# A change to a kernel

A Trainium2 kernel in raw Bass for eight cores. Each change is traced through the code before it is run; then its result is given, and at the end why.

## The inputs

From the reference program:

~~~python
D_MODEL = 1024
BATCH = 8
SEQ = 2048
DEPTH = 1
DEC_BATCH = 128
DEC_SEQ = 1
D_MIX = D_MODEL
C_CONV = D_MIX // 2
CONV_WIDTH = 31
DN_HEADS = 4
DN_DK = (D_MIX - C_CONV) // DN_HEADS
DN_DV = DN_DK
DN_QK = DN_HEADS * DN_DK
DN_V = DN_HEADS * DN_DV
QKV_COLS = 2 * DN_QK + DN_V
SHORT_CONV = 4
DN_CHUNK = 64
N_MEM = 256
MEM_HEADS = 4
MEM_HD = D_MODEL // MEM_HEADS
D_FF = -(-8 * D_MODEL // (3 * 256)) * 256
O_GLU_A = 0
O_GLU_B = C_CONV
O_QKV = 2 * C_CONV
O_Z = O_QKV + QKV_COLS
O_BETA = O_Z + DN_V
O_DECAY = O_BETA + DN_HEADS
IN_COLS = O_DECAY + DN_HEADS
def setup_inputs(seed: int = 0) -> dict:
    key = jax.random.key(seed)
    ks = jax.random.split(key, 32)
    def nrm(k, shape, scale):
        return jax.random.normal(k, shape, jnp.float32) * scale
    def gain(k, shape):
        return 1.0 + 0.05 * jax.random.normal(k, shape, jnp.float32)
    dt = jnp.exp(jax.random.uniform(ks[10], (DEPTH, DN_HEADS), jnp.float32, math.log(1e-3), math.log(1e-1)))
    return {
        'x_prompt': nrm(ks[0], (BATCH, SEQ, D_MODEL), 1.0),
        'x_sample': nrm(ks[1], (DEC_BATCH, DEC_SEQ, D_MODEL), 1.0),
        'mem_prompt': nrm(ks[2], (BATCH, N_MEM, D_MODEL), 1.0),
        'cache_conv': nrm(ks[3], (DEPTH, DEC_BATCH, CONV_WIDTH - 1, C_CONV), 0.5),
        'state_short_conv': nrm(ks[4], (DEPTH, DEC_BATCH, SHORT_CONV - 1, QKV_COLS), 1.0),
        'state_delta': nrm(ks[5], (DEPTH, DEC_BATCH, DN_HEADS, DN_DK, DN_DV), 0.1),
        'cache_mem_k': nrm(ks[6], (DEPTH, DEC_BATCH, N_MEM, MEM_HEADS, MEM_HD), 1.0),
        'cache_mem_v': nrm(ks[7], (DEPTH, DEC_BATCH, N_MEM, MEM_HEADS, MEM_HD), 1.0),
        'norm_mix': gain(ks[8], (DEPTH, D_MODEL)),
        'w_in': nrm(ks[9], (DEPTH, D_MODEL, IN_COLS), D_MODEL ** -0.5),
        'conv_w': nrm(ks[11], (DEPTH, CONV_WIDTH, C_CONV), CONV_WIDTH ** -0.5),
        'conv_b': nrm(ks[12], (DEPTH, C_CONV), 0.02),
        'conv_ln_g': gain(ks[13], (DEPTH, C_CONV)),
        'conv_ln_b': nrm(ks[14], (DEPTH, C_CONV), 0.02),
        'sc_w': nrm(ks[15], (DEPTH, SHORT_CONV, QKV_COLS), SHORT_CONV ** -0.5),
        'a_log': jnp.log(jax.random.uniform(ks[16], (DEPTH, DN_HEADS), jnp.float32, 1.0, 16.0)),
        'dt_bias': dt + jnp.log(-jnp.expm1(-dt)),
        'dn_norm': gain(ks[17], (DEPTH, DN_DV)),
        'w_out': nrm(ks[18], (DEPTH, D_MIX, D_MODEL), D_MIX ** -0.5),
        'norm_mem_q': gain(ks[19], (DEPTH, D_MODEL)),
        'norm_mem_kv': gain(ks[20], (DEPTH, D_MODEL)),
        'w_mq': nrm(ks[21], (DEPTH, D_MODEL, MEM_HEADS * MEM_HD), D_MODEL ** -0.5),
        'w_mk': nrm(ks[22], (DEPTH, D_MODEL, MEM_HEADS * MEM_HD), D_MODEL ** -0.5),
        'w_mv': nrm(ks[23], (DEPTH, D_MODEL, MEM_HEADS * MEM_HD), D_MODEL ** -0.5),
        'w_mo': nrm(ks[24], (DEPTH, MEM_HEADS * MEM_HD, D_MODEL), (MEM_HEADS * MEM_HD) ** -0.5),
        'norm_ffn': gain(ks[25], (DEPTH, D_MODEL)),
        'w_gate': nrm(ks[26], (DEPTH, D_MODEL, D_FF), D_MODEL ** -0.5),
        'w_up': nrm(ks[27], (DEPTH, D_MODEL, D_FF), D_MODEL ** -0.5),
        'w_down': nrm(ks[28], (DEPTH, D_FF, D_MODEL), D_FF ** -0.5),
        'norm_f': gain(ks[29], (D_MODEL,)),
    }
~~~

## The kernel

This version passes the check below. Parts that the changes do not touch are left out, as marked.

~~~python
import numpy as np
import concourse.bass as bass
import concourse.mybir as mybir
from contextlib import ExitStack
from concourse.bass_utils import run_bass_kernel_spmd
F32 = mybir.dt.float32
BF16 = mybir.dt.bfloat16
AF = mybir.ActivationFunctionType
ALU = mybir.AluOpType
AX = mybir.AxisListType
T = 2048
NS = 16
TT = T + NS
NT = 16
D = 1024
# ... lines 16 to 38 left out
NCST = C_ID32 + 32
PC_CONVW, PC_CONVB, PC_LNG, PC_LNB, PC_SCW, PC_DN, PC_ALOG, PC_DTB, PC_W4 = 0, 124, 128, 132, 136, 184, 185, 186, 187
NPC = PC_W4 + 128
PR_GMIX, PR_GMQ, PR_GFFN, PR_GKV, PR_GF, PR_DN4, PR_ALOG, PR_DTB = 0, 1024, 2048, 3072, 4096, 5120, 5632, 5636
NPR = 5640
def make_params(inp):
    pc = np.zeros((128, NPC), np.float32)
    pc[:, PC_CONVW:PC_CONVW + 124] = inp["conv_w"][0].reshape(31, 4, 128).transpose(2, 1, 0).reshape(128, 124)
    pc[:, PC_CONVB:PC_CONVB + 4] = inp["conv_b"][0].reshape(4, 128).T
    pc[:, PC_LNG:PC_LNG + 4] = inp["conv_ln_g"][0].reshape(4, 128).T
    pc[:, PC_LNB:PC_LNB + 4] = inp["conv_ln_b"][0].reshape(4, 128).T
    pc[:, PC_SCW:PC_SCW + 48] = inp["sc_w"][0].reshape(4, 12, 128).transpose(2, 1, 0).reshape(128, 48)
    pc[:, PC_DN] = inp["dn_norm"][0]
    w32 = np.concatenate([inp["conv_w"][0], np.zeros((1, 512), np.float32)])
    pc[:, PC_W4:PC_W4 + 128] = w32.reshape(8, 4, 16, 32).transpose(1, 3, 2, 0).reshape(128, 128)
    pc[:4, PC_ALOG] = inp["a_log"][0]
    pc[:4, PC_DTB] = inp["dt_bias"][0]
    pr = np.zeros((128, NPR), np.float32)
    bc = lambda v: np.broadcast_to(np.asarray(v, np.float32).reshape(1, -1), (128, np.asarray(v).size))
    pr[:, PR_GMIX:PR_GMIX + 1024] = bc(inp["norm_mix"][0])
    pr[:, PR_GMQ:PR_GMQ + 1024] = bc(inp["norm_mem_q"][0])
    pr[:, PR_GFFN:PR_GFFN + 1024] = bc(inp["norm_ffn"][0])
    pr[:, PR_GKV:PR_GKV + 1024] = bc(inp["norm_mem_kv"][0])
    pr[:, PR_GF:PR_GF + 1024] = bc(inp["norm_f"])
    pr[:, PR_DN4:PR_DN4 + 512] = bc(np.tile(inp["dn_norm"][0], 4))
    pr[:, PR_ALOG:PR_ALOG + 4] = bc(inp["a_log"][0])
# ... lines 65 to 71 stand in the diff
class Counts:
    def __init__(self, table):
        self.table = table
        self.now = {}
        self.at = {}
    def up(self, name, by, step):
        self.now[name] = self.now.get(name, 0) + by
        self.at[(name,) + step] = self.now[name]
        return by
# ... lines 81 to 91 left out
    def wait_ge(self, name, value):
        if self.seen.get(name, 0) < value:
            self.seen[name] = value
            self.e.wait_ge(self.sems[name], value)
# ... lines 96 to 102 left out
    def t(self, shape, dt, name):
        nb = 2 if dt == BF16 else 4
        for s in shape[1:]:
            nb *= s
        nb = (nb + 63) // 64 * 64
        assert self.off + nb <= self.top, ("SBUF overflow", name, self.off, nb, self.top)
        self.n += 1
        h = self.nc.alloc_sbuf_tensor_at("%s_%s%d" % (name, self.tag, self.n), list(shape), dt, offset=self.off)
        self.off += nb
        return h
def build_nc():
    first = Counts(None)
    names = ["%s_%s" % (e, s) for e in ("pe", "act", "dve", "pool") for s in STAGES]
    program(bass.Bass("TRN2", target_bir_lowering=False), first, names + list(LOADS) + list(STORES) + ["bar"])
# ... lines 117 to 119 left out
def program(nc, C, names):
    def dr(name, shape, out=False):
        return nc.dram_tensor(name, list(shape), F32, kind="ExternalOutput" if out else "ExternalInput").ap()
    x_p = dr("x_p", [T, D]); x_s = dr("x_s", [NS, D]); mem = dr("mem", [256, D])
    cconv = dr("cconv", [NS * 30, 512]); ssc = dr("ssc", [NS * 3, 1536]); sdel = dr("sdel", [NS * 4, 128, 128])
    cmk = dr("cmk", [NS, 256, 1024]); cmv = dr("cmv", [NS, 256, 1024])
    w_in = dr("w_in", [D, 3080]); w_out = dr("w_out", [D, D]); w_mq = dr("w_mq", [D, D]); w_mk = dr("w_mk", [D, D])
    w_mv = dr("w_mv", [D, D]); w_mo = dr("w_mo", [D, D]); w_gate = dr("w_gate", [D, DFF]); w_up = dr("w_up", [D, DFF])
    w_down = dr("w_down", [DFF, D])
    cst_d = dr("cst", [128, NCST]); pc_d = dr("pc", [128, NPC]); pr_d = dr("pr", [128, NPR])
    gcd = nc.dram_tensor("gcd", [2, 64, 128], F32).ap()
    y_p = dr("y_p", [T, D], True); y_s = dr("y_s", [NS, D], True)
# ... lines 132 to 136 left out
    def up(name, *step):
        return sems[name], C.up(name, 1, step)
    def up16(name, *step):
        return sems[name], C.up(name, 16, step)
    def on(name, *step):
        return name, C.value(name, step)
    ps = [nc.alloc_psum_tensor("ps%d" % i, [128, 512], F32) for i in range(8)]
    psb = [p[:].bitcast(BF16) for p in ps]
    HS = [slice(h * 128, (h + 1) * 128) for h in range(4)]
    BLK = [(i * 512, 512) for i in range(4)] + [(T, NS)]
    BLKM = [(0, 512), (512, 512), (1024, 347), (1371, 347), (1718, 346)]
    BLKF = [(i * 413, 413) for i in range(4)] + [(1652, 412)]
    def rows(t):
        return 128 if t < NT else NS
    A = Alloc(nc, tag="m")
    cst = A.t([128, NCST], F32, "cst")
    pc = A.t([128, NPC], F32, "pc")
# ... lines 154 to 156 left out
    gam = A.t([128, 1024], F32, "gam")
    ident_f = cst[:, C_ID:C_ID + 128]
    Uf = cst[:, C_U:C_U + 128]
    SLf = cst[:, C_SL:C_SL + 128]
    onef = cst[:, C_ONE:C_ONE + 128]
    njunk = A.t([128, 1024], BF16, "njunk")
    nxn = [A.t([128, 1024], BF16, "nxn%d" % i) for i in range(3)]
    nrs = [A.t([128, 8], F32, "nrs%d" % i) for i in range(3)]
# ... lines 165 to 169 left out
    hT = Alloc(nc, offH, offC, "m").t([128, 8, TT], BF16, "hT")
    B = Alloc(nc, offH, offC, "u4")
    U4 = [B.t([128, 4, 1056], BF16, "U4%d" % i) for i in range(2)]
    cT = B.t([128, 4, T], BF16, "cT")
    B = Alloc(nc, offC, offC + 16640, "up")
    upad = [B.t([128, T + 32], BF16, "upad%d" % i) for i in range(4)]
    mT = gam[:].bitcast(BF16).rearrange("p (c n) -> p c n", c=8)
# ... lines 177 to 185 left out
    dn1 = A.t([128, 128], F32, "dn1")
    kdc = A.t([128, 64], F32, "kdc")
    egl = A.t([128, 64], F32, "egl")
    gck = A.t([128, 64], F32, "gck")
    gcp = A.t([128, 64], F32, "gcp")
    rnS = A.t([128, 2, 4, NS], F32, "rnS")
    bgall = A.t([128, 64], F32, "bgall")
# ... lines 193 to 198 stand in the diff
    B = Alloc(nc, mX, mXe, "b")
    xin = [B.t([128, 1024], F32, "xin%d" % i) for i in range(6)]
    prb = B.t([128, 16], F32, "prb")
    negA = B.t([4, 1], F32, "negA")
    gsum = B.t([128, NT, 4], F32, "gsum")
    gts = B.t([4, 2, NS], F32, "gts")
    us = B.t([128, 4, NS, 32], BF16, "us")
    sig = [B.t([128, 512], F32, "sig%d" % i) for i in range(2)]
    cvp = B.t([128, NS, 31], F32, "cvp")
    cvs = B.t([128, 4, NS], F32, "cvs")
    cc_in = B.t([120, 4, 512], F32, "ccin")
# ... lines 210 to 212 left out
    utail = B.t([128, 4, 32], F32, "utail")
    unew_s = B.t([128, 4, NS], F32, "unews")
    B = Alloc(nc, mX, mXe, "q")
    qT = B.t([128, 4, TT], BF16, "qT")
    kT = B.t([128, 4, TT], BF16, "kT")
# ... lines 218 to 239 left out
    ss_in = B.t([48, 1536], F32, "ssin")
# ... lines 241 to 294 left out
    qa = B.t([128, 8, TT], BF16, "qa")
# ... lines 296 to 299 left out
    aoT = Alloc(nc, offH, offC, "at").t([128, 8, TT], BF16, "aoT")
# ... lines 301 to 317 left out
    h3 = B.t([128, 8, TT], BF16, "h3")
# ... lines 319 to 323 left out
    aT = B.t([128, 11, TT], BF16, "aT")
    sgf = [B.t([128, 512], F32, "sgf%d" % i) for i in range(2)]
    def mm8(pe, out, lhs, rhs):
        for kc in range(7):
            pe.e.matmul(out, lhsT=lhs(kc), rhs=rhs(kc), start=(kc == 0), stop=False)
        return pe.e.matmul(out, lhsT=lhs(7), rhs=rhs(7), start=False, stop=True)
    def load_w(pool, dst, wd, r0, nk, c0, ncols, sem, step):
        for k in range(nk):
            pool.e.dma_start(out=dst[:, k, 0:ncols],
                             in_=wd[r0 + k * 128:r0 + (k + 1) * 128, c0:c0 + ncols]).then_inc(*up16(sem, *step))
    def barrier(e, k):
        e.e.drain().then_inc(*up("bar", k, e.name))
# ... lines 336 to 341 stand in the diff
            ready(act, i)
# ... lines 343 to 357 stand in the diff
            act.wait_ge(*on("pe_n", "tp", j))
            act.e.activation(out=dst(i), in_=psb[j % 2].rearrange("p (c n) -> p c n", c=8)[:, :, 0:n],
# ... lines 360 to 380 stand in the diff
        if 0 <= i < L and (j0 + i) % 2 == 1:
            j, n = j0 + i, ns[i]
            dve.wait_ge(*on("pe_n", "tp", j))
            if j == JM:
                dve.wait_ge(*on("dve_n", "xn", JM + 1))
            dve.e.tensor_copy(out=dst(i),
                              in_=psb[j % 2].rearrange("p (c n) -> p c n", c=8)[:, :, 0:n]).then_inc(
                *up("dve_n", "ev", j))
    def norm_pe(pe, j, n):
        pe.wait_ge(*on("dve_n", "xn", j))
        if j >= 2:
            pe.wait_ge(*on("act_n" if j % 2 == 0 else "dve_n", "ev", j - 2))
        for kc in range(8):
            ins = pe.e.transpose(out=psb[j % 2][:, kc * 128:kc * 128 + n],
                                 in_=nxn[j % 3][:n, kc * 128:(kc + 1) * 128], identity=idb[:n, :n])
        ins.then_inc(*up("pe_n", "tp", j))
    def normed(e, j):
        e.wait_ge(*on("act_n", "ev", j - j % 2))
        e.wait_ge(*on("dve_n", "ev", j - 1 + j % 2))
    J1, JM, J2, J3 = 0, 17, 19, 36
    N17 = [128] * 16 + [NS]
    def in_hT(i):
        return hT[:, :, i * 128:i * 128 + N17[i]]
    def by_gam(i):
        return gam
    N19 = N17 + [128, 128]
    def xin_src(i):
        return xin[i % 6][:N19[i], :]
    def xin_ready(e, i):
        e.wait_ge(*on("xin%d" % (i % 6), i))
        if e.name == "dve":
            e.wait_ge(*(on("gam", 0) if i < JM else on("gkv")))
    def in_hT_mT(i):
        return in_hT(i) if i < JM else mT[:, :, (i - JM) * 128:(i - JM + 1) * 128]
    def by_gam_gkv(i):
        return gam if i < JM else gkv
    def x_tile(t):
        return x_p[t * 128:(t + 1) * 128, :] if t < NT else x_s[:, :]
    def sp_start(sp):
        sp.e.dma_start(out=cst[:], in_=cst_d[:, :]).then_inc(*up16("cst"))
        sp.e.dma_start(out=pc[:], in_=pc_d[:, :]).then_inc(*up16("pc"))
        sp.e.dma_start(out=gam[:], in_=pr_d[:, PR_GMIX:PR_GMIX + 1024]).then_inc(*up16("gam", 0))
        sp.e.dma_start(out=gkv[:], in_=pr_d[:, PR_GKV:PR_GKV + 1024]).then_inc(*up16("gkv"))
        for t in range(19):
            if t >= 6:
# ... lines 426 to 434 stand in the diff
        dve.wait_ge(*on("cst"))
        dve.e.tensor_copy(out=idb[:], in_=cst[:, C_ID:C_ID + 128]).then_inc(*up("dve_c", "idb"))
        dve.e.tensor_copy(out=oneb[:], in_=cst[:, C_ONE:C_ONE + 128]).then_inc(*up("dve_c", "oneb"))
# ... lines 438 to 458 stand in the diff
        act.e.activation(out=prb[:, 8:12], in_=prb[:, 0:4], func=AF.Exp).then_inc(*up("act_g", "prb"))
        act.wait_ge(*on("pc"))
        act.e.activation(out=negA[:], in_=pc[0:4, PC_ALOG:PC_ALOG + 1], func=AF.Exp).then_inc(*up("act_g", "nega"))
        pv = ps[2][:, 0:128].rearrange("p (t c) -> p t c", c=8)
        act.wait_ge(*on("pe_g", "mm"))
        act.e.activation(out=btok[:], in_=pv[:, :, 0:4], func=AF.Exp, scale=-1.0).then_inc(*up("act_g", "bexp"))
        act.wait_ge(*on("dve_g", "add"))
        act.e.activation(out=gsum[:], in_=gsum[:], func=AF.Exp).then_inc(*up("act_g", "gexp"))
        act.wait_ge(*on("act_g", "gexp"))
        act.e.activation(out=gsum[:], in_=gsum[:], func=AF.Ln, bias=1.0).then_inc(*up("act_g", "gln"))
        act.wait_ge(*on("pe_g", "mms"))
        act.e.activation(out=gbS[:, 0, :], in_=ps[3][0:4, 0:NS], func=AF.Exp,
                         scale=-1.0).then_inc(*up("act_g", "sb"))
        act.e.activation(out=gts[:, 0, :], in_=ps[3][0:4, 16:16 + NS], func=AF.Exp,
                         bias=pc[0:4, PC_DTB:PC_DTB + 1]).then_inc(*up("act_g", "sg"))
        act.wait_ge(*on("act_g", "sg"))
        act.e.activation(out=gts[:, 1, :], in_=gts[:, 0, :], func=AF.Ln, bias=1.0).then_inc(*up("act_g", "sl"))
    def dve_gates(dve):
        pv = ps[2][:, 0:128].rearrange("p (t c) -> p t c", c=8)
        dve.wait_ge(*on("act_g", "prb"))
        dve.e.tensor_scalar(out=prb[:, 8:12], in0=prb[:, 8:12], scalar1=-1.0, scalar2=None,
                            op0=ALU.mult).then_inc(*up("dve_g", "prb"))
        dve.wait_ge(*on("act_g", "nega"))
        dve.e.tensor_scalar(out=negA[:], in0=negA[:], scalar1=-1.0, scalar2=None,
                            op0=ALU.mult).then_inc(*up("dve_g", "nega"))
        dve.wait_ge(*on("act_g", "bexp"))
        dve.e.tensor_scalar(out=btok[:], in0=btok[:], scalar1=1.0, scalar2=None,
                            op0=ALU.add).then_inc(*up("dve_g", "b1"))
        dve.e.tensor_tensor(out=gsum[:], in0=pv[:, :, 4:8],
                            in1=prb[:, 4:8].unsqueeze(1).to_broadcast([128, NT, 4]),
                            op=ALU.add).then_inc(*up("dve_g", "add"))
        dve.wait_ge(*on("dve_g", "b1"))
        dve.e.reciprocal(out=btok[:], in_=btok[:]).then_inc(*up("dve_g", "btok"))
        dve.wait_ge(*on("act_g", "gln"))
        dve.wait_ge(*on("dve_g", "prb"))
        dve.e.tensor_tensor(out=gtok[:], in0=gsum[:], in1=prb[:, 8:12].unsqueeze(1).to_broadcast([128, NT, 4]),
                            op=ALU.mult).then_inc(*up("dve_g", "gtok"))
        dve.wait_ge(*on("act_g", "sb"))
        dve.e.tensor_scalar(out=gbS[:, 0, :], in0=gbS[:, 0, :], scalar1=1.0, scalar2=None,
                            op0=ALU.add).then_inc(*up("dve_g", "sb1"))
        dve.wait_ge(*on("dve_g", "sb1"))
        dve.e.reciprocal(out=gbS[:, 0, :], in_=gbS[:, 0, :]).then_inc(*up("dve_g", "sb"))
# ... lines 501 to 517 stand in the diff
            for g4 in range(4):
# ... lines 519 to 589 stand in the diff
            dve.e.tensor_tensor(
                out=cvp[:], in0=us[:, c, :, 0:31],
                in1=pc[:, PC_CONVW + c * 31:PC_CONVW + c * 31 + 31].unsqueeze(1).to_broadcast([128, NS, 31]),
                op=ALU.mult).then_inc(*up("dve_u", "cvp", c))
            dve.wait_ge(*on("dve_u", "cvp", c))
            dve.e.tensor_reduce(out=cvs[:, c, :], in_=cvp[:], axis=AX.X, op=ALU.add).then_inc(*up("dve_u", "cvs", c))
            dve.wait_ge(*on("dve_u", "cvs", c))
            dve.e.tensor_scalar(out=cTs[:, c, :], in0=cvs[:, c, :], scalar1=pc[:, PC_CONVB + c:PC_CONVB + c + 1],
                                scalar2=None, op0=ALU.add).then_inc(*up("dve_u", "cTs", c))
    def sp_glu_stage(sp):
        sp.wait_ge(*on("act_u", "otl"))
        sp.e.dma_start(out=nconv_p[:, :], in_=otl[0:30, :]).then_inc(*up16("out"))
        sp.wait_ge(*on("act_u", "otl2"))
        sp.e.dma_start(out=nconv_s[:, 29, :], in_=otl2[:, :]).then_inc(*up16("out"))
    NQ = 60
    QSL = (2, 0, 1)
    def qi(i):
        ch, bi = i // 5, i % 5
        return ch // 4, ch % 4, ch, bi, BLK[bi][0], BLK[bi][1]
    def pe_q0(pe, i):
        grp, hh, ch, bi, t0, n = qi(i)
# ... lines 611 to 614 left out
        mm8(pe, ps[i % 2][:, 0:n], lambda kc: wsl[QSL[grp]][:, kc, hh * 128:(hh + 1) * 128],
            lambda kc: hT[:, kc, t0:t0 + n]).then_inc(*up("pe_q", "mm", i))
    def pe_q1(pe, i):
        grp, hh, ch, bi, t0, n = qi(i)
# ... lines 619 to 631 left out
    TRI = {i: n for n, i in enumerate(TRS)}
    def pe_q2(pe, i):
        grp, hh, ch, bi, t0, n = qi(i)
# ... lines 635 to 641 left out
        for tl in range(4):
            src = kT[:, hh, t0 + tl * 128:t0 + (tl + 1) * 128] if grp == 1 else vtmp[i % 2][:, HS[tl]]
            ins = pe.e.transpose(out=psb[5 + k % 2][:, HS[tl]], in_=src, identity=idb[:])
        ins.then_inc(*up("pe_q", "tr", i))
    def pe_q3(pe, i):
        grp, hh, ch, bi, t0, n = qi(i)
        if grp == 2:
            return
        pe.wait_ge(*on("dve_q", "sq", i))
# ... lines 651 to 660 left out
    def act_q0(act, i):
        grp, hh, ch, bi, t0, n = qi(i)
        if bi == 4:
            act.wait_ge(*on("pe_q", "mm", i))
            act.e.activation(out=pres[:, ch, :, 3:4], in_=ps[i % 2][:, 0:NS].unsqueeze(2),
                             func=AF.Copy).then_inc(*up("act_q", "psn", ch))
    def act_q1(act, i):
        grp, hh, ch, bi, t0, n = qi(i)
# ... lines 669 to 679 left out
    def act_q2(act, i):
        grp, hh, ch, bi, t0, n = qi(i)
# ... lines 682 to 684 left out
        act.e.activation(out=ktok[:, bi * 4:(bi + 1) * 4, hh * 128:(hh + 1) * 128],
                         in_=psb[5 + TRI[i] % 2][:, 0:512].rearrange("p (t d) -> p t d", t=4),
                         func=AF.Copy).then_inc(*up("act_q", "ktok", i))
    def dve_q0(dve, i):
        grp, hh, ch, bi, t0, n = qi(i)
# ... lines 690 to 718 left out
    def dve_q1(dve, i):
        grp, hh, ch, bi, t0, n = qi(i)
# ... lines 721 to 726 left out
        dve.e.tensor_tensor(out=sqb[i % 2][:, 0:n], in0=src, in1=src, op=ALU.mult).then_inc(*up("dve_q", "sq", i))
    def dve_q2(dve, i):
        grp, hh, ch, bi, t0, n = qi(i)
# ... lines 730 to 737 left out
    def pe_cum(pe):
        pe.wait_ge(*on("dve_g", "gtok"))
# ... lines 740 to 743 left out
        pe.e.matmul(ps[7][:, 256:320], lhsT=onef, rhs=gt, start=True, stop=True).then_inc(*up("pe_g", "cum"))
    def pe_cumT(pe):
        pe.wait_ge(*on("dve_g", "gcq"))
        pe.wait_ge(*on("act_g", "lnr"))
        pe.e.transpose(out=ps[4][0:64, 0:128], in_=gck[:], identity=ident_f)
        pe.e.transpose(out=ps[4][0:64, 128:256], in_=gcq[:], identity=ident_f).then_inc(*up("pe_g", "cumT"))
# ... lines 750 to 752 left out
    def act_cum(act):
# ... lines 754 to 763 left out
        act.e.activation(out=rnS[:, 0, :, :].rearrange("p h s -> p (h s)"), in_=ps[7][:, 0:64], func=AF.Ln,
                         scale=128.0, bias=128e-6).then_inc(*up("act_g", "rq"))
        act.e.activation(out=rnS[:, 1, :, :].rearrange("p h s -> p (h s)"), in_=ps[7][:, 64:128], func=AF.Ln,
                         bias=1e-6).then_inc(*up("act_g", "rk"))
# ... lines 768 to 783 left out
        dve.e.tensor_tensor(out=gcp[:], in0=lnb[:], in1=gcum[:], op=ALU.add).then_inc(*up("dve_g", "gb"))
# ... lines 785 to 791 left out
        sp.e.dma_start(out=dn1[:], in_=pr_d[:, PR_DN4:PR_DN4 + 128]).then_inc(*up16("dn1"))
        sp.wait_ge(*on("act_g", "gcT"))
        sp.e.dma_start(out=gcd.rearrange("a r c -> r a c"), in_=gcT[:].rearrange("r (a c) -> r a c", a=2)).then_inc(
            *up16("gcd"))
# ... lines 796 to 804 left out
        for step in range(NQ + 3):
# ... lines 806 to 834 left out
        for step in range(NQ + 3):
# ... lines 836 to 856 left out
        for step in range(NQ + 3):
# ... lines 858 to 870 left out
        sp.e.dma_start(out=ss_in[:, :], in_=ssc[:, :]).then_inc(*up16("ssin"))
        sp.e.dma_start(out=nsc_s[:, 0:2, :],
                       in_=ssc.rearrange("(s j) c -> s j c", j=3)[:, 1:3, :]).then_inc(*up16("out"))
        sp_cum(sp)
        sp.wait_ge(*on("act_q", "otp", 2))
        sp.e.dma_start(out=nsc_p[:, :], in_=otp[0:3, :]).then_inc(*up16("st_otp", 0))
        sp.wait_ge(*on("act_q", "otp2", 2))
        sp.e.dma_start(out=nsc_s[:, 2, :], in_=otp[:, :]).then_inc(*up16("st_otp", 1))
# ... lines 879 to 937 left out
    def pe_d(pe, t, f):
        s, tk = t % 2, toks(t)
        A, B = ps[2 * s], ps[2 * s + 1]
# ... lines 941 to 1037 left out
    def act_d(act, t, f):
        s = t % 2
        A = ps[2 * s]
# ... lines 1041 to 1068 left out
        elif f == 9:
            act.wait_ge(*on("pe_d", "O", t))
            act.e.activation(out=H24(TTm[t % 2][0:64, :])[:, :, 1, :],
                             in_=A[0:64, 0:256].rearrange("p (h n) -> p h n", h=4), func=AF.Copy,
                             scale=-1.0).then_inc(*up("act_d", "O", t))
# ... lines 1074 to 1104 left out
    def dve_d(dve, t, f):
        s = t % 2
        A, B = ps[2 * s], ps[2 * s + 1]
# ... lines 1108 to 1221 left out
        g, half = j // 2, j % 2
        c, bi = g // 4, g % 4
# ... lines 1224 to 1236 left out
    def act_cve(act, g):
        c, bi = g // 4, g % 4
        act.wait_ge(*on("pe_u", "conv", g))
        act.e.activation(out=cT[:, c, bi * 512:(bi + 1) * 512], in_=ps[6 + g % 2][:, :], func=AF.Identity,
                         bias=pc[:, PC_CONVB + c:PC_CONVB + c + 1]).then_inc(*up("act_u", "cT", g))
# ... lines 1242 to 1272 left out
    def act_ln(act, bi, p):
# ... lines 1274 to 1280 left out
        elif p == 4:
# ... lines 1282 to 1284 left out
            act.e.activation(out=lnv[:, 0:n], in_=lnv[:, 0:n], func=AF.Exp,
                             scale=-0.5).then_inc(*up("act_ln", "r", bi))
        elif p == 7:
            for c in range(4):
                act.wait_ge(*on("dve_ln", "nrm", bi * 4 + c))
                act.e.activation(out=ln_src(c, bi), in_=lnt[c][:, 0:n], func=AF.Silu,
                                 scale=pc[:, PC_LNG + c:PC_LNG + c + 1],
                                 bias=pc[:, PC_LNB + c:PC_LNB + c + 1]).then_inc(*up("act_ln", "c", bi * 4 + c))
# ... lines 1293 to 1336 left out
        wd, od, half = KVL[li]
# ... lines 1338 to 1398 left out
        od, half = KVL[li][1:]
        sp.wait_ge(*on("act_kv", "e", v))
        sp.e.dma_start(out=od[i * 128:(i + 1) * 128, half * 512:(half + 1) * 512],
                       in_=mo_f[i][:]).then_inc(*up16("st_mo%d" % i, li * 2 + i))
# ... lines 1403 to 1415 left out
        sp.e.dma_start(out=S0[s % 2][:],
                       in_=sdel[s * 4:(s + 1) * 4, :, :].rearrange("h d e -> d h e")).then_inc(
            *up16("S0_%d" % (s % 2), k))
    def sp_dstore(sp, s):
        sp.wait_ge(*on("dve_ds", "Sn", s))
        sp.e.dma_start(out=ndel_s[s * 4:(s + 1) * 4, :, :].rearrange("h d e -> d h e"),
                       in_=Sn[s % 2][:]).then_inc(*up16("st_sn%d" % (s % 2), s))
# ... lines 1423 to 1567 left out
        for bi in range(5):
# ... lines 1569 to 1607 left out
        for i, step in enumerate(main):
# ... lines 1609 to 1678 left out
        sp.e.dma_start(out=gam[:], in_=pr_d[:, PR_GMQ:PR_GMQ + 1024]).then_inc(*up16("gam", 2))
# ... lines 1680 to 1711 left out
        for step in range(NT + 4):
# ... lines 1713 to 1724 left out
        for step in range(NT + 4):
            norm_act(act, J2, x1_src, N17, x1_ready, in_h2, step, (0, 1, 3))
    def dve_out(dve):
        for step in range(NT + 4):
# ... lines 1729 to 1741 left out
    def h2_block(kc, bi):
        t0, n = BLKM[bi]
# ... lines 1744 to 1754 left out
    def act_mq(act):
        for c in range(8):
            for bi, (t0, n) in enumerate(BLKM):
                g = c * 5 + bi
                act.wait_ge(*on("pe_mq", "qa", g))
                act.e.activation(out=qa[:, c, t0:t0 + n], in_=ps[g % 2][:, 0:n], func=AF.Copy,
                                 scale=1.0 / 16).then_inc(*up("act_mq", "qa", g))
# ... lines 1762 to 1789 left out
    def act_at1(act, t):
# ... lines 1791 to 1794 left out
        for h in range(4):
            ins = act.e.activation(out=ex[p][:, h * 256:(h + 1) * 256],
                                   in_=ps[2 * p + h // 2][:, (h % 2) * 256:(h % 2) * 256 + 256], func=AF.Exp,
                                   bias=msm[p][:, 3:4], accum_out=msm[p][:, 4 + h:5 + h])
# ... lines 1799 to 1803 left out
        dve.e.reciprocal(out=m[:, 8:12], in_=m[:, 4:8]).then_inc(*up("dve_at", "rc", t))
# ... lines 1805 to 1847 left out
        for step in range(NT + 3):
# ... lines 1849 to 1855 left out
        for step in range(1, NT + 3):
# ... lines 1857 to 1865 left out
        for step in range(NT + 3):
# ... lines 1867 to 1944 left out
        for half in range(2):
            ins = act.e.activation(out=oall[:, half * 512:(half + 1) * 512], in_=ps[half][0:64, :], func=AF.Copy)
        ins.then_inc(*up("act_as", "oall"))
    def dve_sattn(dve):
# ... lines 1949 to 1968 left out
        dve.e.reciprocal(out=smm[:, 3:4], in_=smm[:, 2:3]).then_inc(*up("dve_as", "rc"))
        dve.wait_ge(*on("dve_as", "rc"))
# ... lines 1971 to 1980 left out
    def x2_ready(e, i):
        if e.name == "act":
            e.wait_ge(*on("dve_mo", "x1", i))
        else:
            e.wait_ge(*on("gam", 3))
    def in_h3(i):
        return h3[:, :, i * 128:i * 128 + N17[i]]
    def pe_mo(pe):
        pe.wait_ge(*on("wmo", 1))
        for step in range(NT + 4):
# ... lines 1991 to 1996 left out
            for half in range(2):
                mm8(pe, ps[(t % 3) * 2 + 2 + half][:n, :], lambda kc: aoT[:, kc, c0:c0 + n],
                    lambda kc: wmo[half][:, kc, :]).then_inc(*up("pe_mo", "mm", t, half))
# ... lines 2000 to 2002 left out
        for step in range(NT + 4):
            norm_act(act, J3, x1_src, N17, x2_ready, in_h3, step, (0, 1, 3))
    def dve_mo(dve):
        for step in range(NT + 4):
# ... lines 2007 to 2022 left out
    def sp_ffn(sp):
        sp.e.dma_start(out=gam[:], in_=pr_d[:, PR_GFFN:PR_GFFN + 1024]).then_inc(*up16("gam", 3))
        sp.wait_ge(*on("dve_n", "xn", J3 + 16))
        sp.e.dma_start(out=gam[:], in_=pr_d[:, PR_GF:PR_GF + 1024]).then_inc(*up16("gam", 4))
        for t in range(NT + 1):
            sp.wait_ge(*on("dve_f", "y", t))
            dst = y_p[t * 128:(t + 1) * 128, :] if t < NT else y_s[:, :]
            sp.e.dma_start(out=dst, in_=x1[:rows(t), t, :]).then_inc(*up16("st_y", t))
# ... lines 2031 to 2037 left out
    def pool_ffn(pool):
        pool_gu(pool, 0)
        for idx, (fh, gi) in enumerate(GU):
            if idx + 1 < len(GU):
                pool_gu(pool, idx + 1)
            if gi == 2 or gi == 4:
# ... lines 2044 to 2046 left out
                load_w(pool, wdn[half], w_down, fh * 1408, 11, half * 512, 512, "wdn%d" % half, (fh,))
    def pe_ffn(pe):
        normed(pe, J3 + 16)
        pe.wait_ge(*on("dve_mo", "x1", NT))
        for fh in range(2):
            for gi in range(6):
# ... lines 2053 to 2055 left out
                for cc in range(2 if gi < 5 else 1):
                    for bi, (t0, n) in enumerate(BLKF):
                        q = FQI[(fh, gi, cc, bi)]
# ... lines 2059 to 2063 left out
                        mm8(pe, ps[bg][:, 0:n], lambda kc: wg[sl][:, kc, cc * 128:(cc + 1) * 128],
                            lambda kc: h3[:, kc, t0:t0 + n])
                        mm8(pe, ps[bu][:, 0:n], lambda kc: wu[sl][:, kc, cc * 128:(cc + 1) * 128],
                            lambda kc: h3[:, kc, t0:t0 + n]).then_inc(*up("pe_f", "gu", q))
# ... lines 2068 to 2078 left out
    def act_ffn(act):
        for q, (fh, gi, cc, bi) in enumerate(FQ):
# ... lines 2081 to 2084 left out
            act.e.activation(out=sgf[q % 2][:, 0:n], in_=ps[(q % 4) * 2][:, 0:n],
                             func=AF.Silu).then_inc(*up("act_f", "sg", q))
        for t in range(NT + 1):
            n = rows(t)
            act.wait_ge(*on("dve_f", "x", FDI[(1, 1, t)]))
            act.wait_ge(*on("act_f", "sq", t - 1) if t >= 1 else on("act_n", "sq", J3 + 16))
            if t >= 2:
                act.wait_ge(*on("dve_f", "y", t - 2))
            act.e.activation(out=njunk[:n, :], in_=x1[:n, t, :], func=AF.Square,
                             accum_out=fs[t % 2][:n, 0:1]).then_inc(*up("act_f", "sq", t))
            act.wait_ge(*on("dve_f", "ms", t))
            act.e.activation(out=fs[t % 2][:n, 2:3], in_=fs[t % 2][:n, 1:2],
                             func=AF.Sqrt).then_inc(*up("act_f", "sd", t))
    def dve_ffn(dve):
        for fh in range(2):
            if fh == 1:
                dve.wait_ge(*on("pe_f", "dn", FDI[(0, 1, 16)]))
            for q, (qfh, gi, cc, bi) in enumerate(FQ):
                if qfh != fh:
                    continue
                t0, n = BLKF[bi]
                dve.wait_ge(*on("act_f", "sg", q))
                dve.e.tensor_tensor(out=aT[:, gi * 2 + cc, t0:t0 + n], in0=ps[(q % 4) * 2 + 1][:, 0:n],
                                    in1=sgf[q % 2][:, 0:n], op=ALU.mult).then_inc(*up("dve_f", "a", q))
            for half in range(2):
                hs = slice(half * 512, (half + 1) * 512)
                for t in range(17):
# ... lines 2112 to 2115 left out
                    dve.e.tensor_tensor(out=x1[:n, t, hs], in0=ps[r % 8][:n, :], in1=x1[:n, t, hs],
                                        op=ALU.add).then_inc(*up("dve_f", "x", r))
# ... lines 2118 to 2120 left out
    def dve_fnorm(dve, t):
        n, f = rows(t), fs[t % 2]
        if t == 0:
            dve.wait_ge(*on("gam", 4))
        dve.wait_ge(*on("act_f", "sq", t))
        dve.e.tensor_scalar(out=f[:n, 1:2], in0=f[:n, 0:1], scalar1=1.0 / 1024, scalar2=1e-6, op0=ALU.mult,
                            op1=ALU.add).then_inc(*up("dve_f", "ms", t))
        dve.wait_ge(*on("act_f", "sd", t))
        dve.e.reciprocal(out=f[:n, 3:4], in_=f[:n, 2:3]).then_inc(*up("dve_f", "rc", t))
        dve.wait_ge(*on("dve_f", "rc", t))
        dve.e.scalar_tensor_tensor(out=x1[:n, t, :], in0=x1[:n, t, :], scalar=f[:n, 3:4], in1=gam[:n, :],
                                   op0=ALU.mult, op1=ALU.mult).then_inc(*up("dve_f", "y", t))
# ... lines 2133 to 2142 stand in the diff
        barrier(pe, 1)
        for step in WEAVE:
            pe_step(pe, *step)
        barrier(pe, 2)
        pe_out(pe)
        pe_mq(pe)
        pe_attn(pe)
        barrier(pe, 3)
        pe_sattn(pe)
        barrier(pe, 4)
        pe_mo(pe)
# ... lines 2154 to 2163 stand in the diff
        barrier(act, 1)
        for step in WEAVE:
            act_step(act, *step)
        barrier(act, 2)
        act_out(act)
        act_mq(act)
        act_attn(act)
        barrier(act, 3)
        act_sattn(act)
        barrier(act, 4)
        act_mo(act)
        act_ffn(act)
# ... lines 2176 to 2185 stand in the diff
        dve.e.memset(Sst[:], 0.0).then_inc(*up("dve_d", "S0"))
        dve.e.memset(Sb[0][:], 0.0).then_inc(*up("dve_d", "Sb0"))
        for i in range(2):
            dve.e.memset(H24(TTm[i][64:128, :])[:, :, 0, :], 0.0).then_inc(*up("dve_d", "TT0"))
        for step in WEAVE:
            dve_step(dve, *step)
# ... lines 2192 to 2206 left out
        for step in WEAVE:
# ... lines 2208 to 2219 left out
    def sp_program(e):
        sp = Eng(e, "sp", sems)
# ... lines 2222 to 2228 left out
        for step in WEAVE:
            sp_step(sp, *step)
        sp.wait_ge(*on("dve_d", "S", NT - 1))
        sp.e.dma_start(out=ndel_p.rearrange("h d e -> d h e"), in_=H4(Sst[:])).then_inc(*up16("out"))
# ... lines 2233 to 2251 left out
def kernel(**inputs):
# ... lines 2253 to 2256 left out
    cst = make_consts()
    pc, pr = make_params(inp)
    f = lambda a: np.ascontiguousarray(a, dtype=np.float32)
    shared = {
        "w_in": f(inp["w_in"][0]), "w_out": f(inp["w_out"][0]), "w_mq": f(inp["w_mq"][0]), "w_mk": f(inp["w_mk"][0]),
        "w_mv": f(inp["w_mv"][0]), "w_mo": f(inp["w_mo"][0]), "w_gate": f(inp["w_gate"][0]),
        "w_up": f(inp["w_up"][0]), "w_down": f(inp["w_down"][0]), "cst": cst, "pc": pc, "pr": pr,
# ... lines 2264 to 2292 left out
~~~

## The check

Each version is built for the chip and then run in the instruction-level simulator with its race detector on. The run must end, and the outputs must be finite and agree with the reference within bounds. A version can fail by a data race, a semaphore race, a deadlock, NaN or inf, wrong values, a read of memory that it has not written, or a refusal by the build. The simulator fills memory that was never written with NaN and refuses most reads of bytes that still belong to an earlier tile.

## Change 1, to the kernel above

~~~diff
--- before.py
+++ after.py
@@ -65,7 +65,7 @@
     pr[:, PR_DTB:PR_DTB + 4] = bc(inp["dt_bias"][0])
     return pc, pr
 STAGES = ("c", "n", "g", "u", "ln", "q", "z", "d", "ds", "o", "kv", "mq", "at", "as", "mo", "f")
-LOADS = ("sh0", "sh1", "cst", "pc", "gam", "xin0", "xin1", "xin2", "xin3", "xin4", "xin5", "w0", "w1", "w2", "prb", "cc", "ssin", "dn1", "gcd", "R0", "R1", "S0_0", "S0_1",
+LOADS = ("sh0", "sh1", "cst", "pc", "gam", "xin0", "xin1", "xin2", "xin3", "xin4", "xin5", "w0", "w1", "w2", "wga", "prb", "cc", "ssin", "dn1", "gcd", "R0", "R1", "S0_0", "S0_1",
          "wo", "xr0", "xr1", "gkv", "wk0", "wk1", "wq", "KV0", "KV1", "KV2", "KV3", "KV4", "KV5", "wmo",
          "gu0", "gu1", "wdn0", "wdn1")
 STORES = ("out", "st_sn0", "st_sn1", "st_mo0", "st_mo1", "st_y", "st_otp")
@@ -193,6 +193,7 @@
     cTs = A.t([128, 4, NS], BF16, "cTs")
     dTs = A.t([128, 4, NS], BF16, "dTs")
     id32b = A.t([128, 32], BF16, "id32b")
+    wga = A.t([128, 8, 8], BF16, "wga")
     m_w = A.off
     wsl = [A.t([128, 8, 512], BF16, "wsl%d" % i) for i in range(3)]
     A1 = A
@@ -336,6 +337,14 @@
         e.wait_ge("bar", 5 * (k + 1))
     def norm_act(act, j0, src, ns, ready, dst, step, lags=(0, 1, 2)):
         L = len(ns)
+        ir = step - lags[1]
+        if 0 <= ir < L:
+            j, n = j0 + ir, ns[ir]
+            act.wait_ge(*on("act_n", "sq", j))
+            if j >= 3:
+                act.wait_ge(*on("dve_n", "xn", j - 3))
+            act.e.activation(out=nrs[j % 3][:n, 1:2], in_=nrs[j % 3][:n, 0:1], func=AF.Ln, scale=1.0 / 1024,
+                             bias=1e-6).then_inc(*up("act_n", "ln", j))
         i = step - lags[0]
         if 0 <= i < L:
             j, n = j0 + i, ns[i]
@@ -343,15 +352,14 @@
             if j >= 1:
                 act.wait_ge(*on("act_n", "sq", j - 1))
             if j >= 3:
-                act.wait_ge(*on("dve_n", "xn", j - 3))
+                act.wait_ge(*on("act_n", "ln", j - 3))
             act.e.activation(out=njunk[:n, :], in_=src(i), func=AF.Square,
                              accum_out=nrs[j % 3][:n, 0:1]).then_inc(*up("act_n", "sq", j))
-        i = step - lags[1]
-        if 0 <= i < L:
-            j, n = j0 + i, ns[i]
-            act.wait_ge(*on("dve_n", "ms", j))
-            act.e.activation(out=nrs[j % 3][:n, 2:3], in_=nrs[j % 3][:n, 1:2],
-                             func=AF.Sqrt).then_inc(*up("act_n", "sd", j))
+        if 0 <= ir < L:
+            j, n = j0 + ir, ns[ir]
+            act.wait_ge(*on("act_n", "ln", j))
+            act.e.activation(out=nrs[j % 3][:n, 3:4], in_=nrs[j % 3][:n, 1:2], func=AF.Exp,
+                             scale=-0.5).then_inc(*up("act_n", "rc", j))
         i = step - lags[2]
         if 0 <= i < L and (j0 + i) % 2 == 0:
             j, n = j0 + i, ns[i]
@@ -360,21 +368,13 @@
                              func=AF.Copy).then_inc(*up("act_n", "ev", j))
     def norm_dve(dve, j0, src, ns, ready, dst, gain, step, lags=(0, 1, 2)):
         L = len(ns)
-        i = step - lags[0]
-        if 0 <= i < L:
-            j, n = j0 + i, ns[i]
-            dve.wait_ge(*on("act_n", "sq", j))
-            dve.e.tensor_scalar(out=nrs[j % 3][:n, 1:2], in0=nrs[j % 3][:n, 0:1], scalar1=1.0 / 1024, scalar2=1e-6,
-                                op0=ALU.mult, op1=ALU.add).then_inc(*up("dve_n", "ms", j))
         i = step - lags[1]
         if 0 <= i < L:
             j, n = j0 + i, ns[i]
-            dve.wait_ge(*on("act_n", "sd", j))
-            dve.e.reciprocal(out=nrs[j % 3][:n, 3:4], in_=nrs[j % 3][:n, 2:3]).then_inc(*up("dve_n", "rc", j))
             if j >= 3:
                 dve.wait_ge(*on("pe_n", "tp", j - 3))
             ready(dve, i)
-            dve.wait_ge(*on("dve_n", "rc", j))
+            dve.wait_ge(*on("act_n", "rc", j))
             dve.e.scalar_tensor_tensor(out=nxn[j % 3][:n, :], in0=src(i), scalar=nrs[j % 3][:n, 3:4],
                                        in1=gain(i)[:n, :], op0=ALU.mult, op1=ALU.mult).then_inc(*up("dve_n", "xn", j))
         i = step - lags[2]
@@ -426,9 +426,10 @@
                 sp.wait_ge(*on("dve_n", "xn", t - 6))
             src = x_tile(t) if t < JM else mem[(t - JM) * 128:(t - JM + 1) * 128, :]
             sp.e.dma_start(out=xin[t % 6][:N19[t], :], in_=src).then_inc(*up16("xin%d" % (t % 6), t))
-        sp.e.dma_start(out=prb[:, 0:8], in_=pr_d[:, PR_ALOG:PR_ALOG + 8]).then_inc(*up16("prb"))
-        for g4 in range(4):
-            sp.e.dma_start(out=cc_in[:, g4, :], in_=cconv[g4 * 120:(g4 + 1) * 120, :]).then_inc(*up16("cc"))
+            if t == 7:
+                sp.e.dma_start(out=prb[:, 0:8], in_=pr_d[:, PR_ALOG:PR_ALOG + 8]).then_inc(*up16("prb"))
+                for g4 in range(4):
+                    sp.e.dma_start(out=cc_in[:, g4, :], in_=cconv[g4 * 120:(g4 + 1) * 120, :]).then_inc(*up16("cc"))
         sp.e.dma_start(out=nconv_s[:, 0:29, :],
                        in_=cconv.rearrange("(s j) c -> s j c", j=30)[:, 1:30, :]).then_inc(*up16("out"))
     def dve_consts(dve):
@@ -438,21 +439,21 @@
         dve.e.tensor_scalar(out=onesc[:], in0=cst[:, C_ONE:C_ONE + 128], scalar1=1.0 / 512, scalar2=None,
                             op0=ALU.mult).then_inc(*up("dve_c", "onesc"))
     def pool_start(pool):
-        load_w(pool, wsl[2], w_in, 0, 8, 3072, 8, "w2", ("g",))
         load_w(pool, wsl[0], w_in, 0, 8, 0, 512, "w0", ("ua",))
         load_w(pool, wsl[1], w_in, 0, 8, 512, 512, "w1", ("ub",))
-        pool.wait_ge(*on("pe_g", "mms"))
+        load_w(pool, wga, w_in, 0, 8, 3072, 8, "wga", ())
         load_w(pool, wsl[2], w_in, 0, 8, 1024, 512, "w2", ("q",))
     def pe_gates(pe):
-        pe.wait_ge(*on("w2", "g"))
+        pe.wait_ge(*on("wga"))
         normed(pe, J1 + 16)
+        pe.wait_ge(*on("dve_u", "u", NU - 1))
         for t in range(NT):
             ins = mm8(pe, ps[2][:, t * 8:t * 8 + 8], lambda kc: hT[:, kc, t * 128:(t + 1) * 128],
-                      lambda kc: wsl[2][:, kc, 0:8])
+                      lambda kc: wga[:, kc, :])
         ins.then_inc(*up("pe_g", "mm"))
         for half in range(2):
             ins = mm8(pe, ps[3][0:4, half * 16:half * 16 + NS],
-                      lambda kc: wsl[2][:, kc, half * 4:half * 4 + 4], lambda kc: hT[:, kc, T:TT])
+                      lambda kc: wga[:, kc, half * 4:half * 4 + 4], lambda kc: hT[:, kc, T:TT])
         ins.then_inc(*up("pe_g", "mms"))
     def act_gates(act):
         act.wait_ge(*on("prb"))
@@ -501,17 +502,10 @@
         dve.wait_ge(*on("act_g", "sl"))
         dve.e.tensor_scalar(out=gbS[:, 1, :], in0=gts[:, 1, :], scalar1=negA[:, 0:1], scalar2=None,
                             op0=ALU.mult).then_inc(*up("dve_g", "sg"))
-    def pe_glu(pe, c):
-        for bi, (t0, n) in enumerate(BLK):
-            g = c * 5 + bi
-            ba, bb = (g % 2) * 2, (g % 2) * 2 + 1
-            if g >= 2:
-                pe.wait_ge(*on("dve_u", "u", g - 2))
-            mm8(pe, ps[ba][:, 0:n], lambda kc: wsl[0][:, kc, c * 128:(c + 1) * 128],
-                lambda kc: hT[:, kc, t0:t0 + n])
-            mm8(pe, ps[bb][:, 0:n], lambda kc: wsl[1][:, kc, c * 128:(c + 1) * 128],
-                lambda kc: hT[:, kc, t0:t0 + n]).then_inc(*up("pe_u", "glu", g))
-    def pe_glu_stage(pe):
+    def glu_unit(g):
+        bi, c = g // 4, g % 4
+        return bi, c, BLK[bi][0], BLK[bi][1], 2 + (g % 2) * 2
+    def pe_cc(pe):
         pe.wait_ge(*on("cc"))
         pe.wait_ge(*on("cst"))
         for c in range(4):
@@ -519,71 +513,98 @@
                 k = c * 4 + g4
                 if k >= 2:
                     pe.wait_ge(*on("act_u", "cc", k - 2))
-                pe.e.transpose(out=ps[4 + k % 2][:, 0:120], in_=cc_in[:, g4, c * 128:(c + 1) * 128],
+                pe.e.transpose(out=ps[6 + k % 2][:, 0:120], in_=cc_in[:, g4, c * 128:(c + 1) * 128],
                                identity=ident_f[0:120, 0:120]).then_inc(*up("pe_u", "cc", k))
-        pe.wait_ge(*on("w0", "ua"))
-        pe.wait_ge(*on("w1", "ub"))
-        pe.wait_ge(*on("act_g", "sg"))
-        pe.wait_ge(*on("dve_g", "add"))
-        for c in range(4):
-            pe_glu(pe, c)
-        pe.wait_ge(*on("dve_u", "u", 18))
+    def pe_glu(pe, g):
+        bi, c, t0, n, b = glu_unit(g)
+        if g == 0:
+            pe.wait_ge(*on("w0", "ua"))
+            pe.wait_ge(*on("w1", "ub"))
+        normed(pe, min(bi * 4 + 3, 16))
+        if g >= 2:
+            pe.wait_ge(*on("dve_u", "u", g - 2))
+        mm8(pe, ps[b][:, 0:n], lambda kc: wsl[0][:, kc, c * 128:(c + 1) * 128], lambda kc: hT[:, kc, t0:t0 + n])
+        mm8(pe, ps[b + 1][:, 0:n], lambda kc: wsl[1][:, kc, c * 128:(c + 1) * 128],
+            lambda kc: hT[:, kc, t0:t0 + n]).then_inc(*up("pe_u", "glu", g))
+    def act_glu(act, g):
+        bi, c, t0, n, b = glu_unit(g)
+        act.wait_ge(*on("pe_u", "glu", g))
+        if g >= 2:
+            act.wait_ge(*on("dve_u", "u", g - 2))
+        act.e.activation(out=sig[g % 2][:, 0:n], in_=ps[b + 1][:, 0:n], func=AF.Exp, scale=-1.0).then_inc(
+            *up("act_u", "sig", g))
+    def dve_glu(dve, g):
+        bi, c, t0, n, b = glu_unit(g)
+        dve.wait_ge(*on("act_u", "sig", g))
+        dve.e.tensor_scalar(out=sig[g % 2][:, 0:n], in0=sig[g % 2][:, 0:n], scalar1=1.0, scalar2=None,
+                            op0=ALU.add).then_inc(*up("dve_u", "sig1", g))
+        dve.wait_ge(*on("dve_u", "sig1", g))
+        dve.e.reciprocal(out=sig[g % 2][:, 0:n], in_=sig[g % 2][:, 0:n]).then_inc(*up("dve_u", "sigr", g))
+        dve.wait_ge(*on("dve_u", "sigr", g))
+        if bi < 4:
+            ins = dve.e.tensor_tensor(out=upad[c][:, 30 + t0:30 + t0 + 512], in0=ps[b][:, 0:512],
+                                      in1=sig[g % 2][:, 0:512], op=ALU.mult)
+            if bi == 3:
+                ins.then_inc(*up("dve_u", "utail", c))
+                ins = dve.e.tensor_tensor(out=utail[:, c, 0:30], in0=ps[b][:, 482:512], in1=sig[g % 2][:, 482:512],
+                                          op=ALU.mult)
+        else:
+            ins = dve.e.tensor_tensor(out=unew_s[:, c, :], in0=ps[b][:, 0:NS], in1=sig[g % 2][:, 0:NS], op=ALU.mult)
+        ins.then_inc(*up("dve_u", "u", g))
+    NU = 20
+    LAGU = 6
+    def pe_front(pe):
+        for step in range(NU + LAGU):
+            if 0 <= step - 2 < 19:
+                norm_pe(pe, J1 + step - 2, N19[step - 2])
+            if step == 10:
+                pe_cc(pe)
+            if 0 <= step - LAGU < NU:
+                pe_glu(pe, step - LAGU)
+        pe_gates(pe)
+        pe.wait_ge(*on("dve_u", "u", NU - 1))
+        pe.wait_ge(*on("act_u", "cc", 15))
         for c in range(4):
             ins = pe.e.transpose(out=ps[4][0:30, c * 128:(c + 1) * 128], in_=utail[:, c, 0:30], identity=ident_f)
         ins.then_inc(*up("pe_u", "otl"))
-        pe.wait_ge(*on("dve_u", "u", 19))
         for c in range(4):
             ins = pe.e.transpose(out=ps[5][0:NS, c * 128:(c + 1) * 128], in_=unew_s[:, c, :], identity=ident_f)
         ins.then_inc(*up("pe_u", "otl2"))
-    def act_glu(act, c):
-        for bi, (t0, n) in enumerate(BLK):
-            g = c * 5 + bi
-            act.wait_ge(*on("pe_u", "glu", g))
-            if g >= 2:
-                act.wait_ge(*on("dve_u", "u", g - 2))
-            act.e.activation(out=sig[g % 2][:, 0:n], in_=ps[(g % 2) * 2 + 1][:, 0:n],
-                             func=AF.Sigmoid).then_inc(*up("act_u", "sig", g))
-        act.wait_ge(*on("dve_u", "u", c * 5 + 4))
-        act.e.activation(out=us[:, c, :, 30:31], in_=unew_s[:, c, :].unsqueeze(2),
-                         func=AF.Copy).then_inc(*up("act_u", "us", c))
-    def act_glu_stage(act):
+    def act_front(act):
+        for step in range(NU + LAGU):
+            norm_act(act, J1, xin_src, N19, xin_ready, in_hT_mT, step)
+            if step == 10:
+                for c in range(4):
+                    for g4 in range(4):
+                        k = c * 4 + g4
+                        act.wait_ge(*on("pe_u", "cc", k))
+                        act.e.activation(out=us[:, c, g4 * 4:(g4 + 1) * 4, 0:30],
+                                         in_=ps[6 + k % 2][:, 0:120].rearrange("p (s j) -> p s j", j=30),
+                                         func=AF.Copy).then_inc(*up("act_u", "cc", k))
+            if 0 <= step - LAGU < NU:
+                act_glu(act, step - LAGU)
+        act.wait_ge(*on("dve_u", "u", NU - 1))
         for c in range(4):
-            for g4 in range(4):
-                k = c * 4 + g4
-                act.wait_ge(*on("pe_u", "cc", k))
-                act.e.activation(out=us[:, c, g4 * 4:(g4 + 1) * 4, 0:30],
-                                 in_=ps[4 + k % 2][:, 0:120].rearrange("p (s j) -> p s j", j=30),
-                                 func=AF.Copy).then_inc(*up("act_u", "cc", k))
-        act.wait_ge(*on("pc"))
-        for c in range(4):
-            act_glu(act, c)
+            act.e.activation(out=us[:, c, :, 30:31], in_=unew_s[:, c, :].unsqueeze(2),
+                             func=AF.Copy).then_inc(*up("act_u", "us", c))
+        act_gates(act)
         act.wait_ge(*on("pe_u", "otl"))
         act.e.activation(out=otl[0:30, :], in_=ps[4][0:30, :], func=AF.Copy).then_inc(*up("act_u", "otl"))
         act.wait_ge(*on("pe_u", "otl2"))
         act.e.activation(out=otl2[:, :], in_=ps[5][0:NS, :], func=AF.Copy).then_inc(*up("act_u", "otl2"))
-    def dve_glu_stage(dve):
+    def dve_front(dve):
         for c in range(4):
             dve.e.memset(upad[c][:, 0:30], 0.0).then_inc(*up("dve_u", "pad"))
             dve.e.memset(upad[c][:, 30 + T:32 + T], 0.0).then_inc(*up("dve_u", "pad"))
         dve.wait_ge(*on("pc"))
         dve.wait_ge(*on("cst"))
         dve.e.tensor_copy(out=id32b[:], in_=cst[:, C_ID32:C_ID32 + 32]).then_inc(*up("dve_u", "id32"))
+        for step in range(NU + LAGU):
+            norm_dve(dve, J1, xin_src, N19, xin_ready, in_hT_mT, by_gam_gkv, step)
+            if 0 <= step - LAGU < NU:
+                dve_glu(dve, step - LAGU)
+        dve_gates(dve)
         for c in range(4):
-            for bi, (t0, n) in enumerate(BLK):
-                g = c * 5 + bi
-                ba = (g % 2) * 2
-                dve.wait_ge(*on("act_u", "sig", g))
-                if bi < 4:
-                    ins = dve.e.tensor_tensor(out=upad[c][:, 30 + t0:30 + t0 + 512], in0=ps[ba][:, 0:512],
-                                              in1=sig[g % 2][:, 0:512], op=ALU.mult)
-                    if bi == 3:
-                        ins.then_inc(*up("dve_u", "utail", c))
-                        ins = dve.e.tensor_tensor(out=utail[:, c, 0:30], in0=ps[ba][:, 482:512],
-                                                  in1=sig[g % 2][:, 482:512], op=ALU.mult)
-                else:
-                    ins = dve.e.tensor_tensor(out=unew_s[:, c, :], in0=ps[ba][:, 0:NS], in1=sig[g % 2][:, 0:NS],
-                                              op=ALU.mult)
-                ins.then_inc(*up("dve_u", "u", g))
             dve.wait_ge(*on("act_u", "us", c))
             if c >= 1:
                 dve.wait_ge(*on("dve_u", "cvs", c - 1))
@@ -2133,10 +2154,7 @@
     def pe_program(e):
         pe = Eng(e, "pe", sems)
         pe.wait_ge(*on("dve_c", "idb"))
-        for i in range(19):
-            norm_pe(pe, J1 + i, N19[i])
-        pe_gates(pe)
-        pe_glu_stage(pe)
+        pe_front(pe)
         barrier(pe, 0)
         pe_qkv(pe)
         pe_z(pe)
@@ -2154,10 +2172,7 @@
         pe_ffn(pe)
     def act_program(e):
         act = Eng(e, "act", sems)
-        for step in range(21):
-            norm_act(act, J1, xin_src, N19, xin_ready, in_hT_mT, step)
-        act_gates(act)
-        act_glu_stage(act)
+        act_front(act)
         barrier(act, 0)
         act_qkv(act)
         act_z(act)
@@ -2176,10 +2191,7 @@
     def dve_program(e):
         dve = Eng(e, "dve", sems)
         dve_consts(dve)
-        for step in range(21):
-            norm_dve(dve, J1, xin_src, N19, xin_ready, in_hT_mT, by_gam_gkv, step)
-        dve_gates(dve)
-        dve_glu_stage(dve)
+        dve_front(dve)
         barrier(dve, 0)
         dve_qkv(dve)
         barrier(dve, 1)
~~~

### Trace

1. Hunks in order.
 - `LOADS` gains "wga".
 - SBUF gains `wga` [128,8,8] BF16 (128 B per partition) before `m_w`.
 - `norm_act`: Ln then Exp on ACT replace DVE's `ms`, ACT's Sqrt and DVE's reciprocal; `nrs` columns 0, 1, 3.
 - `norm_dve` keeps only `xn` and the odd evacuation.
 - `sp_start`: `prb` and `cc` loads move to t == 7.
 - `pool_start`: gate weights go to `wga`; `wsl[2]` loads with no wait.
 - `pe_gates` reads `wga` and waits for u 19.
 - GLU: unit g becomes block-major, banks 2 to 5, Sigmoid becomes Exp, add, reciprocal; cc uses banks 6 and 7.
 - The `*_front` functions interleave norm, cc and GLU over 26 steps; gates follow.
 - Programs call the fronts.

2. New semaphore. `load_w(pool, wga, ..., "wga", ())` makes eight increments of 16, so 128 under the key ("wga",). `pe.wait_ge(*on("wga"))` uses the same key and asks for the whole sum, so partial completions cannot satisfy it. After its `("q",)` load "w2" now stands at 128 instead of 256. Counts come from the `Counts` table, so a printed wait on it follows.

3. `nrs` hazards. Take j = 5, slot 2.
 - Square 5 writes column 0, which Ln 2 reads: `act.wait_ge(*on("act_n", "ln", j - 3))`.
 - Ln 5 reads column 0 after `"sq", j`, and writes column 1, which Exp 2 read. It waits for xn 2, and xn 2 waited for rc 2, so Exp 2 is complete.
 - Exp 5 waits for ln 5 and writes column 3, which xn 2 read; that wait precedes it on ACT.
 - xn 5 waits for `"rc", j`.

 The Trainium skill's VectorE page warns that a same-engine read-after-write needs a semaphore, a ScalarE accumulator output included; both ACT pairs have one. The value is exp(-0.5 ln(ss/1024 + 1e-6)), which is the wanted reciprocal root.

4. Is the new Ln operand legal? `bias=1e-6` with Ln is already in the passing `rk` line. That use comes after barriers, whereas here the first use is at ACT step 1. If the constant sits in memory, its initialisation is not in the printed lines. This stays a small open point.

5. `xin` refill. Does SP overwrite a tile that Square still reads? SP waits for xn t-6. That xn waited for rc, whose chain passes through ln and sq of the same tile. Square and xn have both read it. In later norms, the removed `ms` and `sd` waits are replaced by rc, which also implies sq and hence the ACT `ready` wait.

6. Deadlock, first GLU trip. At step 6 PE runs `norm_pe` 4, then glu 0, which needs `normed(3)`: ACT ev 2 (ACT step 4) and DVE ev 3 (DVE step 5). Neither sits behind a GLU wait. ACT step 6 does Ln 5, Square 6, Exp 5, ev 4 (needs tp 4, just issued), then sig 0 (needs glu 0). DVE step 6 does xn 5, ev-odd none, then glu 0. No engine needs a later step of another.

7. Middle trip, step 10.
 - PE: tp 8, then 16 cc transposes, then glu 4, which needs ev 6 and 7 (steps 8 and 9).
 - ACT: ev 8, then cc 0 to 15, then sig 4. PE's cc k waits for ACT's cc k-2, so the two advance together.
 - The cc data are behind xin 7, which waits only for xn 1, DVE step 2. No circle.

8. Last trips. Step 18 gives g = 12, bi = 3, needing ev 15 (DVE step 17). Step 22 gives g = 16, bi = 4, `min(19,16)` = 16: ACT ev 16 from step 18 and DVE ev 15. `hT` columns T to TT are written by ev 16. Step 25 gives g = 19. Norm work ends at step 20 with tp 18, which PE, ACT and DVE all reach. At step 19 DVE issues xn 18 before ev 17, so `"xn", JM + 1` is satisfiable, and every read of `gam` precedes the write of `mT`.

9. PSUM. Norm uses banks 0 and 1, with even j evacuated by ACT and odd by DVE, each waited for as ev j-2. GLU g uses 2,3 when even and 4,5 when odd. Overwriting waits for u g-2; u g-2 followed sig g-2, so both banks have been read. cc uses 6 and 7 with the k-2 wait. Concurrent engines are therefore on different banks, as the Trainium skill's PSUM page demands by bank and quadrant.

10. Could gates collide with the last GLU units? Units 18 (banks 2,3) and 19 (banks 4,5) are finished at u 19, which `pe_gates` awaits. ACT reads bank 2 only after `mm`, while PE continues in bank 3; DVE's read of bank 2 follows bexp. The tail transposes use banks 4 and 5 after u 19. ACT and DVE do not read bank 2 together, since DVE waits for bexp first.

11. `sig` and GLU values. ACT rewrites `sig[g % 2]` only after u g-2. The in-place add and reciprocal are separated by `sig1` and `sigr` waits. For bi = 3 the `utail` increment precedes the u increment on one in-order DVE queue. The result is A/(1+exp(-B)), with A from `wsl[0]` and B from `wsl[1]`; GLU inputs of ordinary scale do not overflow Exp. Block 3 supplies columns 482 to 511 as before, block 4 supplies `unew_s`. `utail` c still follows blocks 0 to 2 of the same c, so a waiter on it sees a full `upad[c]`.

12. Removed waits. `pe_glu_stage` waited for `act_g sg` and `dve_g add` because GLU reused the gate banks; gates now follow. ACT's "pc" wait in `act_glu_stage` went, but `act_gates` waits for "pc" before its use and DVE keeps its own. The Pool wait on `mms` protected `wsl[2]`, which nothing reads before the q load now. `us` column 30 is copied after u 19, and `cvp` waits for `"us", c`, whose count also covers all cc copies.

13. Does earlier writing of `upad`, `sig`, `utail` or `cc_in` meet live tiles? `sig`, `cc_in` and `us` come from the same bump allocator as `xin`, so they are disjoint from it. `upad` lies in offC to offC+16640, after `hT`. The lines defining mX and the place of `gkv` are left out, so an overlap of `upad` with `xin` or `gkv` cannot be excluded from print, though `us` and `sig` already lived alongside `upad`. Growth of 128 B is small.

14. Weighing. No printed line yields a fault. The riskiest new access is GLU reading `hT` while later norms still fill it; `normed(pe, min(bi * 4 + 3, 16))` closes it per block. The residue is the unseen constant initialisation and the unseen region bounds. The forecast is a pass.

Verdict before the run: it passes the check (chance of passing: 80 in 100).

### Result

The version passed the check. It also gave the right result on a Trainium2 chip.

## Why change 1 passed

A near version deadlocked:

~~~text
DeadlockException: Deadlock detected!
simulate(): machine quiescent with 5 timeline(s) still parked — deadlock:
  Core 0: SP waits for DVE, DVE waits for ACT, ACT waits for PE, PE waits for SP.
  Core 0: SP is stuck at I-280 (EventSemaphore, just before kernel.py:428): dve_n (Sem137) is 14 and must be >= 15. DVE I-3813 (TensorScalarPtr, kernel.py:378) would add 1, but comes 8 instructions after I-3805, where DVE is stuck; 64 more instructions would add to it.
[cut]
~~~

From that version to this one:

~~~diff
--- before.py
+++ after.py
@@ -427,7 +427,8 @@
             src = x_tile(t) if t < JM else mem[(t - JM) * 128:(t - JM + 1) * 128, :]
             sp.e.dma_start(out=xin[t % 6][:N19[t], :], in_=src).then_inc(*up16("xin%d" % (t % 6), t))
-        sp.e.dma_start(out=prb[:, 0:8], in_=pr_d[:, PR_ALOG:PR_ALOG + 8]).then_inc(*up16("prb"))
-        for g4 in range(4):
-            sp.e.dma_start(out=cc_in[:, g4, :], in_=cconv[g4 * 120:(g4 + 1) * 120, :]).then_inc(*up16("cc"))
+            if t == 7:
+                sp.e.dma_start(out=prb[:, 0:8], in_=pr_d[:, PR_ALOG:PR_ALOG + 8]).then_inc(*up16("prb"))
+                for g4 in range(4):
+                    sp.e.dma_start(out=cc_in[:, g4, :], in_=cconv[g4 * 120:(g4 + 1) * 120, :]).then_inc(*up16("cc"))
         sp.e.dma_start(out=nconv_s[:, 0:29, :],
                        in_=cconv.rearrange("(s j) c -> s j c", j=30)[:, 1:30, :]).then_inc(*up16("out"))
~~~

The riskiest place is `if step == 10:` followed by `pe_cc(pe)`, because its first line, `pe.wait_ge(*on("cc"))`, now sits inside the norm loop. PE must get `cc` before it can finish step 10, so SP must issue those loads without needing DVE past step 10. `if t == 7:` ensures this: the loads follow xin 7, whose wait is only `xn` 1, which DVE issues in step 2.

In the near version the loads came after all nineteen xin loads, so they were behind SP's waits up to `xn` 12. The message has SP needing `dve_n` >= 15 while it is 14. Counting `xn` plus the odd `ev` increments gives 14 at `xn` 9 (step 10), and 15 is `xn` 10 (step 11), the wait for t = 16. After `xn` 9 the next wait of DVE on ACT is `act_u` "sig" in `dve_glu` 4, and `xn` 10 comes behind it. The printed part gives no PE instruction, but it says that PE waits for SP; of the loads that PE awaits from SP in `pe_front`, only "cc" stands behind SP's stuck wait, so PE is in `pe_cc` and ACT waits in step 10 for its cc transposes. The deciding rule comes from the code: each engine runs its own program in order, and a wait blocks what follows.

In the earlier kernel the late loads were harmless, since `pe_glu_stage` ran after all 19 `norm_pe` calls. The chip result for this version was right; the near version was not run on a chip.

The trace in hindsight. Step 7 decided it: "The cc data are behind xin 7, which waits only for xn 1, DVE step 2." It rests on `if t == 7:`, whose absence deadlocked the near version. Steps 6 and 8 cover the first and the last trips. Step 4 left the initialisation of the `bias=1e-6` constant open, and step 13 left the bounds of `upad` against `xin` and `gkv` open, the latter resting on left-out lines; the passing run settles both for the simulator, and the correct chip output shows no harm from either there.

To carry over. When a consumer is moved into an earlier interleaved loop, find where its load stands in the issuing queue, and check that no wait ahead of that load needs a loop step that the consumer itself holds back.
